# A change to a kernel

A Trainium2 kernel in Tile. Each change is traced through the code before it is run; then its result is given, and at the end why.

## The inputs

From the reference program:

~~~python
D_MODEL = 1024
BATCH = 1
SEQ = 512
DEPTH = 2
DEC_BATCH = 1
DEC_SEQ = 32
PAST_LEN = 512
CHUNK = 64
EPS = 1e-6
D_FF = 2816
PLE_DIM = 256
N_BRANCH = 4
BRANCH_WIDTH = D_MODEL // 2
POOL_WINDOWS = (2, 4, 8, 16)
POOL_GROUPS = len(POOL_WINDOWS)
POOL_GROUP_DIM = BRANCH_WIDTH // POOL_GROUPS
POOL_HIST = max(POOL_WINDOWS) - 1
SB_HEAD_DIM = 64
SB_HEADS = BRANCH_WIDTH // SB_HEAD_DIM
SB_WIDTH = SB_HEADS * SB_HEAD_DIM
SB_BLOCK = 128
GMLP_CHUNK = 128
GMLP_GROUPS = 4
GMLP_GROUP_DIM = BRANCH_WIDTH // GMLP_GROUPS
GLA_HEADS = 4
GLA_DK = BRANCH_WIDTH // (2 * GLA_HEADS)
GLA_DV = BRANCH_WIDTH // GLA_HEADS
GLA_GATE_RANK = 16
GLA_GATE_NORMALIZER = 16.0
IN_SPLITS = (BRANCH_WIDTH,
             SB_WIDTH, SB_WIDTH, SB_WIDTH,
             BRANCH_WIDTH, BRANCH_WIDTH,
             GLA_HEADS * GLA_DK, GLA_HEADS * GLA_DK,
             GLA_HEADS * GLA_DV, GLA_GATE_RANK,
             GLA_HEADS * GLA_DV,
             N_BRANCH * D_MODEL)
~~~

The reference program's inputs, by name, type and shape:

~~~text
x_prompt: float32 [1, 512, 1024]
x_sample: float32 [1, 32, 1024]
p_prompt: float32 [2, 1, 512, 256]
p_sample: float32 [2, 1, 32, 256]
cache_sb_k: float32 [2, 1, 512, 8, 64]
cache_sb_v: float32 [2, 1, 512, 8, 64]
state_pool: float32 [2, 1, 15, 512]
state_gla: float32 [2, 1, 4, 64, 128]
norm_ffn1: float32 [2, 1024]
ffn1_w1: float32 [2, 1024, 2816]
ffn1_w3: float32 [2, 1024, 2816]
ffn1_w2: float32 [2, 2816, 1024]
norm_mix: float32 [2, 1024]
w_in: float32 [2, 1024, 8720]
pool_w: float32 [2, 4, 128, 128]
pool_scale: float32 [2, 512]
sb_q_norm: float32 [2, 64]
sb_k_norm: float32 [2, 64]
gmlp_ws: float32 [2, 4, 128, 128]
gmlp_b: float32 [2, 4, 128]
gla_wa2: float32 [2, 16, 256]
gla_ba: float32 [2, 256]
gla_out_norm: float32 [2, 128]
w_branch: float32 [2, 4, 512, 1024]
w_out: float32 [2, 1024, 1024]
norm_ffn2: float32 [2, 1024]
ffn2_w1: float32 [2, 1024, 2816]
ffn2_w3: float32 [2, 1024, 2816]
ffn2_w2: float32 [2, 2816, 1024]
norm_ple: float32 [2, 1024]
ple_w_gate: float32 [2, 1024, 1024]
ple_w_proj: float32 [2, 256, 1024]
~~~

## The kernel

This version passes the check below. Parts that the changes do not touch are left out, as marked.

~~~python
from contextlib import ExitStack
import numpy as np
import concourse.bass as bass
import concourse.tile as tile
from concourse import mybir
from concourse._compat import with_exitstack
F32 = mybir.dt.float32
F32R = mybir.dt.float32r
BF16 = mybir.dt.bfloat16
U8 = mybir.dt.uint8
AF = mybir.ActivationFunctionType
ALU = mybir.AluOpType
D = 1024
S = 512
NS = 32
T = S + NS
HT = T // 2
DEPTH = 2
DFF = 2816
BW = 512
PLE = 256
EPS = 1e-6
GC = 0.7978845608028654
FF_PARTS = ((0, 8), (8, 8), (16, 6))
OFF = dict(xp=0, q=512, k=1024, v=1536, gu=2048, gv=2560, lq=3072, lk=3328, lv=3584,
           la=4096, lr=4112, g0=4624)
BRANCHES = (0, 2, 3, 1)
LEVELS = (32, 16, 8, 4, 2, 1)
TW = 320
RAW_BUFS, W_BUFS, S_BUFS, T_BUFS = 3, 6, 57, 14
# ... lines 31 to 64 left out
class Weights:
    def __init__(self, nc, raw_p, w_p):
        self.nc, self.raw_p, self.w_p = nc, raw_p, w_p
        self.chunks, self.jobs = [], []
        self.n_dma = self.n_split = self.live = 0
        self.raw_live = 0
        self.late = None
    def chunk(self, src, k0, nk, n0, ncols):
        step = max(1, 1024 // (nk * 128)) * 128
        hs = []
        for c in range(0, ncols, step):
            w = min(step, ncols - c)
            ck = dict(src=src, k0=k0, nk=nk, n0=n0 + c, n=w, left=1, raw=None, queued=False)
            job = dict(ck=ck, c=0, w=w, uses=2 * max(1, w // 128), hi=None, lo=None, queued=False)
            hs += [(job, o) for o in range(0, w, 128)]
        return hs
    def order(self, h):
        job = h[0]
        if not job["queued"]:
            job["queued"] = True
            self.jobs.append(job)
            if not job["ck"]["queued"]:
                job["ck"]["queued"] = True
                self.chunks.append(job["ck"])
    def load(self):
        while self.n_dma < len(self.chunks) and self.raw_live < RAW_BUFS:
            ck = self.chunks[self.n_dma]
            raw = self.raw_p.tile([128, ck["nk"], ck["n"]], F32, tag="raw", name="raw")
            src = ck["src"][ck["k0"] * 128:(ck["k0"] + ck["nk"]) * 128, ck["n0"]:ck["n0"] + ck["n"]]
            self.nc.sync.dma_start(out=raw, in_=src.rearrange("(k p) n -> p k n", p=128))
            ck["raw"] = raw
            self.raw_live += 1
            self.n_dma += 1
    def split_next(self, lower=None):
        job = self.jobs[self.n_split]
        self.n_split += 1
        ck = job["ck"]
        while ck["raw"] is None:
            self.load()
        w = job["w"]
        if w < 128:
            both = self.w_p.tile([128, ck["nk"], 2 * w], F32R, tag="hi", name="hi")
            hi, lo = both[:, :, 0:w], both[:, :, w:2 * w]
        else:
            both = hi = self.w_p.tile([128, ck["nk"], w], F32R, tag="hi", name="hi")
            lo = self.w_p.tile([128, ck["nk"], w], F32R, tag="lo", name="lo")
# ... lines 111 to 113 left out
        def low():
            (lower or self.nc.vector).tensor_tensor(out=lo, in0=src, in1=hi.bitcast(F32), op=ALU.subtract)
            ck["left"] -= 1
            if ck["left"] == 0:
                ck["raw"] = False
                self.raw_live -= 1
            self.load()
# ... lines 121 to 123 left out
    def finish(self):
        if self.late is not None:
            (_, low), self.late = self.late, None
            low()
    def pump(self, n=1):
        self.load()
        for _ in range(n):
            if self.n_split < len(self.jobs) and self.live < W_BUFS:
                self.split_next()
            else:
                self.finish()
    def get(self, h):
        job, o = h
        while job["hi"] is None:
            assert self.live < W_BUFS, "weight slots"
            self.split_next()
        if self.late is not None and self.late[0] is job:
            self.finish()
        return job["hi"], job["lo"], o
    def used(self, h):
        job = h[0]
        job["uses"] -= 1
        if job["uses"] == 0:
            self.live -= 1
@with_exitstack
def tile_encoder_step(ctx: ExitStack, tc: tile.TileContext, a, outs):
    nc = tc.nc
    (y_p, y_s, o_kp, o_vp, o_poolp, o_glap, o_ks, o_vs, o_pools, o_glas, o_gv) = outs
    cst = ctx.enter_context(tc.tile_pool(name="cst", bufs=1))
    lay = ctx.enter_context(tc.tile_pool(name="lay", bufs=2))
    raw_p = ctx.enter_context(tc.tile_pool(name="raw", bufs=RAW_BUFS))
    w_p = ctx.enter_context(tc.tile_pool(name="w", bufs=W_BUFS))
    s_p = ctx.enter_context(tc.tile_pool(name="s", bufs=S_BUFS))
    t_p = ctx.enter_context(tc.tile_pool(name="t", bufs=T_BUFS))
    ps_m = ctx.enter_context(tc.tile_pool(name="ps_m", bufs=4, space=bass.MemoryType.PSUM))
    ps_s = ctx.enter_context(tc.tile_pool(name="ps_s", bufs=4, space=bass.MemoryType.PSUM))
    park = tc.dram_tile([24, 128, T], F32, name="park")
    def st(name, dt=F32, w=T):
        return s_p.tile([128, w], dt, tag="S", name=name)
    def tt_(name="t", dt=F32, w=HT):
        return t_p.tile([128, TW], dt, tag="T", name=name)[:, 0:w]
    def pm():
        return ps_m.tile([128, HT], F32, tag="m", name="pm")
    side = dict(free=4)
    chains = []
    def ps1():
        side["free"] -= 1
        assert side["free"] >= 0
        return ps_s.tile([128, 512], F32, tag="s", name="ps")
    def rel(n=1):
        side["free"] += n
    def need(n):
        while side["free"] < n:
            yield "wait"
    def start(gen, front=False):
        c = dict(gen=gen, done=False)
        chains.insert(0, c) if front else chains.append(c)
        return c
    def step(c):
        try:
            return next(c["gen"]) != "wait"
        except StopIteration:
            c["done"] = True
            chains.remove(c)
            return True
    lead = []
    def tick(n=1):
        side["hot"] = False
        for c in lead:
            if not c["done"] and step(c):
                n -= 1
        if side["hot"]:
            return
        for c in [c for c in chains if c not in lead]:
            if n <= 0:
                break
            if not c["done"] and step(c):
                n -= 1
    def drain(c):
        while not c["done"]:
            if step(c):
                continue
            for x in list(chains):
                if x is not c and not x["done"]:
                    step(x)
    W = Weights(nc, raw_p, w_p)
    NCF = a["cf"].shape[1]
    ident = cst.tile([128, 128], F32, name="ident")
    m1024 = cst.tile([128, 128], F32, name="m1024")
    bd64 = cst.tile([128, 128], F32R, name="bd64")
    m128 = cst.tile([128, 128], F32R, name="m128")
    inv = cst.tile([128, 16], F32, name="inv")
    ntri = cst.tile([128, 128], F32R, name="ntri")
    nones = cst.tile([128, 128], F32R, name="nones")
    causal = cst.tile([128, 128], BF16, name="causal")
    causal_s = cst.tile([128, 64], BF16, name="causal_s")
    ident16 = cst.tile([128, 128], BF16, name="ident16")
    masks = cst.tile([128, 7, 128], U8, name="masks")
    one = cst.tile([128, 1], F32, name="one")
    eps = cst.tile([128, 1], F32, name="eps")
# ... lines 224 to 240 left out
    def ln_set():
        if not act["ln"]:
            nc.scalar.preload_act_table_set("natural_log_exp_and_others")
            act["ln"] = True
    def ln1p(out, x, p=128):
        ln_set()
        nc.scalar.activation(out, x, AF.Ln, bias=one[0:p], scale=1.0)
    def tanh(out, x, scale):
        act["ln"] = False
        nc.scalar.activation(out, x, AF.Tanh, scale=scale)
    def tanh_half(x, w=HT):
        t = tt_("sg")[:, 0:w]
        tanh(t, x, 0.5)
        return t
    def one_more_times(out, t, x):
        nc.vector.scalar_tensor_tensor(out=out, in0=t, scalar=1.0, in1=x, op0=ALU.add, op1=ALU.mult)
    late = []
    def settle():
        fs = list(late)
        late.clear()
        for f in fs:
            f()
    later = late.append
    def split_to(hi, lo, src, now=True):
        def low():
            nc.vector.tensor_tensor(out=lo, in0=src, in1=hi.bitcast(F32), op=ALU.subtract)
        nc.scalar.copy(hi, src)
        low() if now else later(low)
    def rsqrt_of(ps, r):
        ln_set()
        nc.scalar.activation(r, ps, AF.Ln, bias=eps, scale=1.0)
        nc.scalar.activation(r, r, AF.Exp, scale=-0.5)
    def mean(ps, weights, parts):
        for j, x in enumerate(parts):
            nc.tensor.matmul(ps, lhsT=weights, rhs=x, start=j == 0, stop=j == 1)
    def hs(h):
        return slice(h * HT, (h + 1) * HT)
    def mm(ps, wh, pairs, h, first=True, last=True):
        hi, lo, o = W.get(wh)
        n = len(pairs)
        for k, (xh, xl) in enumerate(pairs):
            for j, (w, x) in enumerate(((hi, xh), (hi, xl), (lo, xh))):
                nc.tensor.matmul(ps, lhsT=w[:, k, o:o + 128], rhs=x[:, hs(h)],
                                 start=first and k == 0 and j == 0, stop=last and k == n - 1 and j == 2)
        W.used(wh)
    def unit(fn, ticks=1, pump=1):
        W.pump(pump)
        settle()
        fn()
        tick(ticks)
    class Norm:
        def __init__(self, x, gain):
            self.x, self.gain = x, gain
            self.acc = self.r = None
            self.out = [None] * 8
        def update(self, m, h):
            s = hs(h)
            if self.out[m] is None:
                self.out[m] = (st(f"nh{m}", F32R), st(f"nl{m}", F32R))
            hi, lo = (p[:, s] for p in self.out[m])
            xs, g = self.x[m][:, s], self.gain[:, m:m + 1]
            nc.scalar.mul(hi, xs, g)
            later(lambda: nc.vector.scalar_tensor_tensor(out=lo, in0=xs, scalar=g, in1=hi.bitcast(F32),
                                                         op0=ALU.mult, op1=ALU.subtract))
            self.square(m, s)
        def square(self, m, s):
            xs = self.x[m][:, s]
            if self.acc is None:
                self.acc = st("acc")
            if m == 0:
                nc.scalar.square(self.acc[:, s], xs)
            else:
                q = tt_("sq")
                nc.scalar.square(q, xs)
                eng = nc.gpsimd if m < 7 else nc.vector
                eng.tensor_tensor(out=self.acc[:, s], in0=self.acc[:, s], in1=q, op=ALU.add)
        def stats(self):
            self.r = st("r")
            for h in (0, 1):
                assert side["free"] > 0
                ps = ps1()
                nc.tensor.matmul(ps[:, 0:HT], lhsT=m1024, rhs=self.acc[:, hs(h)], start=True, stop=True)
                rsqrt_of(ps[:, 0:HT], self.r[:, hs(h)])
                rel()
            self.acc = None
        def scale(self, ps, h):
            u = tt_("u")
            self.scale_to(u, ps, h)
            return u
        def scale_to(self, out, ps, h):
            nc.vector.tensor_tensor(out=out, in0=ps, in1=self.r[:, hs(h)], op=ALU.mult)
    def run_tail(n, fn, norm):
        order = [(m, h) for m in range(n - 2) for h in (0, 1)] + [(m, h) for h in (0, 1) for m in (n - 2, n - 1)]
        for m, h in order:
            unit(lambda: fn(m, h))
        if norm is not None:
            mid[:] = [0, norm.stats]
    mid = [0, None]
    def middle(place=0):
        if mid[1] is not None and mid[0] == place:
            f, mid[1] = mid[1], None
            f()
    plan = []
    for L in range(DEPTH):
# ... lines 345 to 362 left out
        def z_plan(key, off, n):
            w_in = a["w_in"][L]
            res = []
            c = off
            while c < off + n:
                w = min(256, off + n - c)
                res += W.chunk(w_in, 0, 8, c, w)
                c += w
            for x in res:
                W.order(x)
            pl[key] = res
# ... lines 374 to 405 left out
    def ffn(p, x, norm, nxt):
        p1, p3, p2 = p
        for part, (f0, nf) in enumerate(FF_PARTS):
            act = [None] * nf
            def f_unit(f, h):
# ... lines 411 to 417 left out
                mm(p_3, p3[f0 + f], norm.out, h)
                if mid[1] is not None:
                    middle(1)
                    u = norm.scale(p_1, h)
# ... lines 422 to 435 left out
            def d_unit(m, h):
                ps = pm()
                mm(ps, p2[part][m], act, h)
                nc.vector.scalar_tensor_tensor(out=x[m][:, hs(h)], in0=ps, scalar=0.25, in1=x[m][:, hs(h)],
                                               op0=ALU.mult, op1=ALU.add)
                if last:
                    nxt.update(m, h)
# ... lines 443 to 448 left out
    def col_vec(dst, src, n):
        nc.gpsimd.dma_start(out=dst, in_=src.rearrange("(k p) -> p k", p=128))
    def first_vector(L):
        v = dict(norm_ffn1=lay.tile([128, 8], F32, tag="norm_ffn1", name="norm_ffn1"))
        col_vec(v["norm_ffn1"], a["norm_ffn1"][L], 8)
        return v
    def layer_vectors(L, v):
        for nm in ("norm_mix", "norm_ffn2", "norm_ple"):
            v[nm] = lay.tile([128, 8], F32, tag=nm, name=nm)
            col_vec(v[nm], a[nm][L], 8)
        v["pool_scale"] = lay.tile([128, 4], F32, tag="pool_scale", name="pool_scale")
        col_vec(v["pool_scale"], a["pool_scale"][L], 4)
        for nm in ("sb_q_norm", "sb_k_norm"):
            v[nm] = lay.tile([128, 1], F32, tag=nm, name=nm)
            for j in (0, 64):
                nc.gpsimd.dma_start(out=v[nm][j:j + 64, :], in_=a[nm][L].rearrange("(p o) -> p o", o=1))
        v["on"] = lay.tile([128, 1], F32, tag="on", name="on")
        col_vec(v["on"], a["gla_out_norm"][L], 1)
        v["wa"] = lay.tile([33, 256], F32, tag="wa", name="wa")
# ... lines 468 to 499 left out
        ps = ps1()
        for g in range(4):
            nc.tensor.transpose(ps[:, g * 128:(g + 1) * 128], ws[:, g * 128:(g + 1) * 128], ident)
        nc.vector.tensor_copy(v["wm"], ps)
        rel()
    def transposed(src, dst, t0, n):
        yield from need(1)
        ps = ps1()
        for g, s in enumerate(src):
            nc.tensor.transpose(ps[0:n, g * 128:(g + 1) * 128], s[:, t0:t0 + n], ident)
        nc.scalar.copy(dst[0:n, 0:128 * len(src)], ps[0:n, 0:128 * len(src)])
        rel()
    def mixing(L, v, x, norm, nxt):
        pl = plan[L]
        def zs(key, epilogue, ticks=2):
            for i in range(len(pl[key])):
                for h in (0, 1):
                    def fn():
                        ps = pm()
                        mm(ps, pl[key][i], norm.out, h)
                        middle()
                        epilogue(i, h, ps)
                    unit(fn, ticks)
        start(mixing_vectors(L, v))
        xp = [st("xp") for _ in range(4)]
        def to(dst):
            return lambda i, h, ps: norm.scale_to(dst[i][:, hs(h)], ps, h)
        zs("xp", to(xp), 1)
        for m in range(8):
            nc.gpsimd.dma_start(out=park[m], in_=x[m])
            x[m] = None
        def pool_chain():
            hist = st("hist")
            nc.gpsimd.dma_start(out=hist[0:15, 0:512], in_=a["state_pool"][L, 0])
            yield
            yield from need(1)
            ps = ps1()
            hst = tt_("hst")[:, 0:64]
            for g in range(4):
                nc.tensor.transpose(ps[:, g * 16:g * 16 + 15], hist[0:15, g * 128:(g + 1) * 128], ident[0:15, 0:15])
            nc.vector.tensor_copy(hst.rearrange("p (g t) -> p g t", g=4)[:, :, 0:15],
                                  ps[:, 0:64].rearrange("p (g t) -> p g t", g=4)[:, :, 0:15])
            rel()
            yield
            tl = st("tl")
            yield from transposed(xp, tl, 480, 64)
            nc.gpsimd.dma_start(out=o_poolp[L, 0], in_=tl[17:32, 0:512])
            nc.gpsimd.dma_start(out=o_pools[L, 0], in_=tl[49:64, 0:512])
            yield
            for g in range(4):
                w = 2 << g
                e = [tt_("es"), tt_("es")]
                nc.vector.tensor_copy(e[0][:, 0:15], hst[:, g * 16:g * 16 + 15])
                nc.vector.tensor_copy(e[0][:, 15:47], xp[g][:, 512:544])
                cur, ce = xp[g], 0
                for j in range(g + 1):
                    d = 1 << j
                    nw = st("ws")
                    nc.vector.tensor_copy(nw[:, 0:d], cur[:, 0:d])
                    nc.vector.tensor_tensor(out=nw[:, d:512], in0=cur[:, d:512], in1=cur[:, 0:512 - d], op=ALU.add)
                    lo_ = 2 * d - 1
                    nc.vector.tensor_tensor(out=e[1 - ce][:, lo_:47], in0=e[ce][:, lo_:47],
                                            in1=e[ce][:, lo_ - d:47 - d], op=ALU.add)
                    cur, ce = nw, 1 - ce
                    if j % 2 == 1:
                        yield
                df = st("df")
                nc.vector.scalar_tensor_tensor(out=df[:, 0:512], in0=cur[:, 0:512], scalar=1.0 / w,
                                               in1=xp[g][:, 0:512], op0=ALU.mult, op1=ALU.subtract)
                nc.vector.tensor_tensor(out=df[:, 0:w - 1], in0=cur[:, 0:w - 1], in1=inv[:, 0:w - 1], op=ALU.mult)
                nc.vector.tensor_tensor(out=df[:, 0:w - 1], in0=df[:, 0:w - 1], in1=xp[g][:, 0:w - 1],
                                        op=ALU.subtract)
                nc.vector.scalar_tensor_tensor(out=df[:, 512:544], in0=e[ce][:, 15:47], scalar=1.0 / w,
                                               in1=xp[g][:, 512:544], op0=ALU.mult, op1=ALU.subtract)
                yield
                yield
                y = st("yq")
                for h in (0, 1):
                    yield from need(1)
                    ps = ps1()
                    nc.tensor.matmul(ps[:, 0:HT], lhsT=v["pool_w"][:, g, :], rhs=df[:, hs(h)], start=True, stop=True)
                    nc.scalar.mul(y[:, hs(h)], ps[:, 0:HT], v["pool_scale"][:, g:g + 1])
                    rel()
                    yield
                nc.gpsimd.dma_start(out=park[16 + g], in_=y)
                xp[g] = None
        c_pool = start(pool_chain())
        v["qg"] = lay.tile([128, 1], F32, tag="qg", name="qg")
        nc.vector.tensor_scalar(v["qg"], v["sb_q_norm"], 0.125, None, op0=ALU.mult)
        v["onh"] = lay.tile([128, 1], F32, tag="onh", name="onh")
        nc.vector.tensor_scalar(v["onh"], v["on"], 0.5, None, op0=ALU.mult)
        la = st("la")
        nc.vector.memset(la[32:33, :], 1.0)
        lq = [st("lq") for _ in range(2)]
        lk = [st("lk") for _ in range(2)]
        def la_unit(h):
            ps = pm()
            both, _, _ = W.get(pl["la"][0])
            for kt in range(8):
                for j in range(2):
                    nc.tensor.matmul(ps[0:32, :], lhsT=both[:, kt, :], rhs=norm.out[kt][j][:, hs(h)],
                                     start=kt == 0 and j == 0, stop=kt == 7 and j == 1)
            W.used(pl["la"][0])
            nc.vector.tensor_tensor(out=la[0:32, hs(h)], in0=ps[0:32, :], in1=norm.r[0:32, hs(h)], op=ALU.mult)
        for h in (0, 1):
            unit(lambda: la_unit(h), 1)
        zs("lq", lambda i, h, ps: nc.vector.scalar_tensor_tensor(out=lq[i][:, hs(h)], in0=ps, scalar=0.125,
                                                                 in1=norm.r[:, hs(h)], op0=ALU.mult, op1=ALU.mult))
        zs("lk", to(lk))
        lvT = [st("lvT") for _ in range(4)]
        zs("lv", to(lvT))
        lvt = [None] * 5
        o = []
        lrs = [None] * 4
        lr_done = []
        def uppers(x, h):
            return x.rearrange("p (b u h) -> p b u h", u=2, h=h)[:, :, 1, :]
        def gla_chain():
            o.extend(st("o") for _ in range(4))
            state = [None]
            lgs = [None] * 5
            def log_gates(i):
                t0 = i * 128
                n = 128 if i < 4 else 32
                lvt[i] = st("lvt")
                yield from transposed(lvT, lvt[i], t0, n)
                yield from need(1)
                ps = ps1()
                nc.tensor.matmul(ps[0:n, 0:256], lhsT=la[0:33, t0:t0 + n], rhs=v["wa"], start=True, stop=True)
                l = tt_("l")
                lsp = tt_("lsp")
                nc.scalar.activation(l[0:n, 0:256], ps[0:n, 0:256], AF.Abs)
                ln_set()
                nc.scalar.activation(l[0:n, 0:256], l[0:n, 0:256], AF.Exp, scale=-1.0)
                ln1p(l[0:n, 0:256], l[0:n, 0:256], n)
                nc.vector.scalar_tensor_tensor(out=lsp[0:n, 0:256], in0=ps[0:n, 0:256], scalar=0.0, in1=l[0:n, 0:256],
                                               op0=ALU.min, op1=ALU.subtract)
                rel()
                lg = st("lg", F32R)
                split_to(lg[0:n, 0:256], lg[0:n, 256:512], lsp[0:n, 0:256], False)
                lgs[i] = lg
            def states(i, n, nch, k2, bl, before, state):
                if i == 4:
                    state[0] = tt_("s0")[:, 0:256]
                    s3 = state[0].rearrange("p (f v) -> p f v", f=2)
                    for f in range(2):
                        nc.gpsimd.dma_start(out=s3[:, f, :],
                                            in_=a["state_gla"][L, 0, 2 * f:2 * f + 2].rearrange("h k v -> (h k) v"))
                for c in range(nch):
                    cn = min(64, n)
                    yield from need(1)
                    ps = ps1()
                    ts = slice(c * 64, c * 64 + cn)
                    for f in range(2):
                        for hh in range(2):
                            nc.tensor.matmul(ps[hh * 64:hh * 64 + 64, f * 128:(f + 1) * 128],
                                             lhsT=k2[ts, f * 128 + hh * 64:f * 128 + hh * 64 + 64],
                                             rhs=lvt[i][ts, f * 256 + hh * 128:f * 256 + hh * 128 + 128],
                                             start=True, stop=True)
                    before.append(state[0])
                    new = tt_("st")[:, 0:256]
                    if state[0] is None:
                        nc.vector.tensor_copy(new, ps[:, 0:256])
                    else:
                        for f in range(2):
                            cs = slice(f * 128, (f + 1) * 128)
                            nc.vector.scalar_tensor_tensor(out=new[:, cs], in0=state[0][:, cs], scalar=bl[f][:, c:c + 1],
                                                           in1=ps[:, cs], op0=ALU.mult, op1=ALU.add)
                    rel()
                    state[0] = new
            yield from log_gates(0)
            yield
            for i in range(5):
                t0 = i * 128
                n = 128 if i < 4 else 32
                yield
                settle()
                lg = lgs[i]
                qe, ke, bl = [], [], []
                for f in range(2):
                    for half in range(2):
                        yield from need(1)
                        ps = ps1()
                        for j in range(2):
                            nc.tensor.matmul(ps[:, 0:4 * n],
                                             lhsT=lg[0:n, j * 256 + f * 128:j * 256 + (f + 1) * 128],
                                             rhs=v["blk"][half][0:n, :, 0:n],
                                             start=j == 0, stop=j == 1)
                        e = st("e")
                        nc.scalar.activation(e[:, 0:4 * n], ps[:, 0:4 * n], AF.Exp)
                        rel()
                        e3 = e[:, 0:4 * n].rearrange("p (l t) -> p l t", l=4)
                        q_, k_ = st("qe"), st("ke")
                        nc.gpsimd.memset(q_[:, 0:4 * n], 0.0)
                        nl = 4 if half == 0 else 3
                        k3 = k_[:, 0:nl * n].rearrange("p (l t) -> p l t", l=nl)
                        if half == 0:
                            qd = [q_[:, l * n:(l + 1) * n].rearrange("p (e t) -> p e t", e=2) for l in range(4)]
                        else:
                            qd = [q_[:, 0:2 * n].rearrange("p (e t) -> p e t", e=2)]
                            qd += [q_[:, l * n:(l + 1) * n].rearrange("p (e t) -> p e t", e=2) for l in (2, 3)]
                            bl.append(tt_("bl"))
                        def decay(f=f, half=half, e3=e3, qd=qd, k3=k3, nl=nl):
                            ks = lk[f][:, t0:t0 + n].rearrange("p (o t) -> p o t", o=1).to_broadcast([128, nl, n])
                            nc.gpsimd.tensor_tensor(out=k3, in0=e3[:, half:half + nl], in1=ks, op=ALU.mult)
                            for e_ in range(2):
                                r = slice(e_ * 64, e_ * 64 + 64)
                                qs = lq[f][r, t0:t0 + n]
                                for l, q2 in enumerate(qd):
                                    h = (LEVELS[0:4], (0,) + LEVELS[4:6])[half][l]
                                    if 2 * h > n:
                                        continue
                                    if h:
                                        nc.vector.tensor_tensor(out=q2[r, e_].rearrange("p (b h) -> p b h", h=h),
                                                                in0=uppers(e3[r, l], h), in1=uppers(qs, h), op=ALU.mult)
                                    else:
                                        nc.vector.tensor_tensor(out=q2[r, e_], in0=e3[r, l], in1=qs, op=ALU.mult)
                            if half == 1:
                                for c in range(2 if i < 4 else 1):
                                    ce = min(64 * c + 63, n - 1)
                                    nc.vector.tensor_copy(bl[f][:, c:c + 1], e3[:, 0, ce:ce + 1])
                        later(decay)
                        qe.append(qd)
                        ke.append(k3)
                    yield
                yield
                lg = lgs[i] = None
                settle()
                yield
                k2 = tt_("k2")
                yield from need(1)
                ps = ps1()
                for f in range(2):
                    nc.tensor.transpose(ps[0:n, f * 128:(f + 1) * 128], ke[2 * f + 1][:, 2, :], ident)
                nc.scalar.copy(k2[0:n, 0:256], ps[0:n, 0:256])
                rel()
                att = st("att")
                nc.vector.memset(att[0:n, 0:4 * n], 0.0)
                att3 = att[0:n, 0:4 * n].rearrange("p (h t) -> p h t", h=4)
                before = []
                nch = 2 if i < 4 else 1
                def scores(group):
                    yield from need(2)
                    banks = (ps1(), ps1())
                    group = [lv for lv in group if 2 * LEVELS[lv] <= n]
                    for j, lv in enumerate(group):
                        for f in range(2):
                            kk, qq = (ke[2 * f][:, lv], qe[2 * f][lv]) if lv < 4 else \
                                (ke[2 * f + 1][:, lv - 4], qe[2 * f + 1][lv - 3])
                            nc.tensor.matmul(banks[f][0:n, j * n:(j + 1) * n], lhsT=kk, rhs=qq, start=True, stop=True)
                    for j, lv in enumerate(group):
                        h = LEVELS[lv]
                        nb = n // (2 * h)
                        mk = uppers(masks[0:n, lv, 0:n], h).rearrange("p (o b) h -> p o b h", o=1)
                        for f in range(2):
                            dst = att3[:, 2 * f:2 * f + 2, :].rearrange("p e (b u h) -> p e b u h", u=2, h=h)
                            src = banks[f][0:n, j * n:(j + 1) * n].rearrange("p (e b h) -> p e b h", e=2, h=h)
                            nc.vector.copy_predicated(dst[:, :, :, 1, :], mk.to_broadcast([n, 2, nb, h]), src)
                    rel(2)
                yield from scores((0, 1, 2, 3))
                yield
                yield from states(i, n, nch, k2, bl, before, state)
                yield from scores((4, 5))
                yield
                yield from need(2)
                banks = (ps1(), ps1())
                for f in range(2):
                    for e_ in range(2):
                        r = slice(e_ * 64, e_ * 64 + 64)
                        nc.tensor.matmul(banks[e_][0:n, f * n:(f + 1) * n], lhsT=lk[f][r, t0:t0 + n],
                                         rhs=lq[f][r, t0:t0 + n], start=True, stop=True)
                mk = masks[0:n, 6:7, 0:n].to_broadcast([n, 2, n])
                for e_ in range(2):
                    nc.vector.copy_predicated(att3[:, e_::2, :], mk,
                                              banks[e_][0:n, 0:2 * n].rearrange("p (f t) -> p f t", f=2))
                rel(2)
                if i < 4:
                    yield from log_gates(i + 1)
                yield
                yield from need(2)
                banks = (ps1(), ps1())
                live = [c for c in range(nch) if before[c] is not None]
                cn = min(64, n)
                for h in range(4):
                    f, e_ = h // 2, h % 2
                    nc.tensor.matmul(banks[f][:, e_ * n:(e_ + 1) * n], lhsT=lvt[i][0:n, h * 128:(h + 1) * 128],
                                     rhs=att3[:, h, :], start=e_ == 0, stop=not live and e_ == 1)
                for c in live:
                    for f in range(2):
                        out = banks[f][:, 0:2 * n].rearrange("p (e t) -> p e t", e=2)[:, :, c * 64:c * 64 + cn]
                        nc.tensor.matmul(out, lhsT=before[c][:, f * 128:(f + 1) * 128],
                                         rhs=qe[2 * f + 1][0][:, :, c * 64:c * 64 + cn],
                                         start=False, stop=c == live[-1])
                for h in range(4):
                    f, e_ = h // 2, h % 2
                    nc.scalar.copy(o[h][:, t0:t0 + n], banks[f][:, e_ * n:(e_ + 1) * n])
                rel(2)
                if i >= 3:
                    dst = (o_glap if i == 3 else o_glas)[L, 0]
                    s3 = state[0].rearrange("p (f v) -> p f v", f=2)
                    for f in range(2):
                        nc.gpsimd.dma_start(out=dst[2 * f:2 * f + 2].rearrange("h k v -> (h k) v"), in_=s3[:, f, :])
                lvt[i] = None
            yield
            lvT.clear()
            lq.clear()
            lk.clear()
            yield from gla_finish()
        def gla_finish():
            while not lr_done:
                yield "wait"
            sq = None
            for h in range(5):
                old = sq
                if h < 4:
                    t = st("sq")
                    nc.scalar.square(t, o[h])
                    sq = (st("sqh", F32R), st("sql", F32R))
                    split_to(sq[0], sq[1], t, False)
                if h > 0:
                    g = h - 1
                    yield from need(2)
                    settle()
                    pss = (ps1(), ps1())
                    for hf in (0, 1):
                        mean(pss[hf][:, 0:HT], m128, [p[:, hs(hf)] for p in old])
                    rs = [tt_("r") for _ in pss]
                    for ps, r in zip(pss, rs):
                        rsqrt_of(ps[:, 0:HT], r)
                    rel(2)
                    def end(g=g, rs=rs):
                        for hf in (0, 1):
                            nc.vector.scalar_tensor_tensor(out=o[g][:, hs(hf)], in0=o[g][:, hs(hf)], scalar=v["onh"],
                                                           in1=rs[hf], op0=ALU.mult, op1=ALU.mult)
                        nc.vector.tensor_tensor(out=o[g], in0=o[g], in1=lrs[g], op=ALU.mult)
                        lrs[g] = None
                        nc.gpsimd.dma_start(out=park[12 + g], in_=o[g])
                        o[g] = None
                    later(end)
                yield
                yield
            settle()
        c_gla = start(gla_chain())
        def gelu_to(dst):
            def ep(i, h, ps):
                u = norm.scale(ps, h)
                t = tt_("ge")
                nc.scalar.activation(t, u, AF.Square, scale=0.044715 ** 0.5)
                def inner():
                    one_more_times(t, t, u)
                    tanh(t, t, GC)
                    nc.scalar.mul(u, u, 0.5)
                    later(lambda: one_more_times(dst[i][:, hs(h)], t, u))
                later(inner)
            return ep
        gv = [st("gv") for _ in range(4)]
        zs("gv", gelu_to(gv))
        gvt = [None] * 5
        def gvt_chain():
            for i in range(5):
                n = 128 if i < 4 else 32
                gvt[i] = st("gvt")
                yield from transposed(gv, gvt[i], i * 128, n)
                yield
            nc.gpsimd.dma_start(out=o_gv[L, 0], in_=gvt[4][0:32, 0:512])
            gv.clear()
        c_gvt = start(gvt_chain())
        gu = [st("gu") for _ in range(4)]
        zs("gu", gelu_to(gu))
        def gmlp_chain():
            drain_to = c_gvt
            while not drain_to["done"]:
                yield "wait"
            for g in range(4):
                yield from need(2)
                ps, p2 = ps1(), ps1()
                for i in range(4):
                    nc.tensor.matmul(ps[:, i * 128:(i + 1) * 128], lhsT=gvt[i][:, g * 128:(g + 1) * 128],
                                     rhs=v["wm"][:, g * 128:(g + 1) * 128], start=True, stop=True)
                nc.tensor.matmul(p2[:, 0:32], lhsT=gvt[4][0:32, g * 128:(g + 1) * 128],
                                 rhs=v["wm"][0:32, g * 128:g * 128 + 32], start=True, stop=True)
                t = st("sg")
                b3 = v["bs"][:, g * 128:(g + 1) * 128].rearrange("p (o t) -> p o t", o=1).to_broadcast([128, 4, 128])
                nc.vector.tensor_tensor(out=t[:, 0:512].rearrange("p (n t) -> p n t", n=4),
                                        in0=ps.rearrange("p (n t) -> p n t", n=4), in1=b3, op=ALU.add)
                nc.vector.tensor_tensor(out=t[:, 512:544], in0=p2[:, 0:32], in1=v["bs"][:, g * 128:g * 128 + 32],
                                        op=ALU.add)
                rel(2)
                nc.vector.tensor_tensor(out=t, in0=t, in1=gu[g], op=ALU.mult)
                nc.gpsimd.dma_start(out=park[8 + g], in_=t)
                gu[g] = None
                yield
            for i in range(5):
                gvt[i] = None
        c_gmlp = start(gmlp_chain())
        def lr_ep(i, h, ps):
            if lrs[i] is None:
                lrs[i] = st("lrs")
            u = norm.scale(ps, h)
            t = tanh_half(u)
            later(lambda: one_more_times(lrs[i][:, hs(h)], t, u))
        zs("lr", lr_ep)
        lr_done.append(True)
        q = [st("q") for _ in range(4)]
        k = [st("k") for _ in range(4)]
        def qk_ep(dst, gain):
            def ep(i, h, ps):
                d = dst[i][:, hs(h)]
                norm.scale_to(d, ps, h)
                sq = []
                def square():
                    t, hi, lo = tt_("sq"), tt_("sqh", F32R), tt_("sql", F32R)
                    nc.scalar.square(t, d)
                    split_to(hi, lo, t, False)
                    sq.extend((hi, lo))
                later(square)
                def post():
                    while not sq:
                        yield "wait"
                    yield "wait"
                    yield "wait"
                    yield from need(1)
                    settle()
                    p = ps1()
                    mean(p[:, 0:HT], bd64, sq)
                    r = tt_("r")
                    rsqrt_of(p[:, 0:HT], r)
                    rel()
                    later(lambda: nc.vector.scalar_tensor_tensor(out=d, in0=d, scalar=gain, in1=r,
                                                                 op0=ALU.mult, op1=ALU.mult))
                qk_posts.append(start(post(), front=True))
            return ep
        qk_posts = []
        zs("q", qk_ep(q, v["qg"]), 3)
        zs("k", qk_ep(k, v["sb_k_norm"]), 3)
        def kout_chain():
            for i in range(5):
                n = 128 if i < 4 else 32
                kt = st("kt")
                yield from transposed(k, kt, i * 128, n)
                dst = o_kp[L, 0, i * 128:i * 128 + n] if i < 4 else o_ks[L, 0]
                nc.gpsimd.dma_start(out=dst.rearrange("t h d -> t (h d)"), in_=kt[0:n, 0:512])
                yield
        vT = [st("vT") for _ in range(4)]
        c_kout = start(kout_chain())
        zs("v", to(vT))
        for c in qk_posts:
            drain(c)
        vt = [None] * 5
        def vt_chain():
            for i in range(5):
                t0 = i * 128 if i < 4 else 416
                vt[i] = st("vt")
                yield from transposed(vT, vt[i], t0, 128)
                if i < 4:
                    nc.gpsimd.dma_start(out=o_vp[L, 0, t0:t0 + 128].rearrange("t h d -> t (h d)"), in_=vt[i][:, 0:512])
                else:
                    nc.gpsimd.dma_start(out=o_vs[L, 0].rearrange("t h d -> t (h d)"), in_=vt[i][96:128, 0:512])
                yield
            vT.clear()
        y_sb = [None] * 4
        class Softplus:
            def __init__(self, z, w, alloc):
                self.z, self.w, self.alloc, self.done = z, w, alloc, False
                self.l = alloc("spl", F32, w)[:, 0:w]
                later(lambda: nc.vector.scalar_tensor_tensor(out=self.l, in0=z, scalar=-1.0, in1=z,
                                                             op0=ALU.mult, op1=ALU.max))
            def outer(self):
                nc.vector.scalar_tensor_tensor(out=self.l, in0=self.z, scalar=0.0, in1=self.l,
                                               op0=ALU.max, op1=ALU.add)
                self.done = True
            def split(self):
                hi, lo = self.alloc("sph", F32R, self.w), self.alloc("spo", F32R, self.w)
                split_to(hi[:, 0:self.w], lo[:, 0:self.w], self.l, False)
                self.l = None
                return hi, lo
        log_jobs = []
        def run_logs():
            ln_set()
            for j in log_jobs:
                nc.scalar.activation(j.l, j.l, AF.Exp, scale=-1.0)
            for j in log_jobs:
                ln1p(j.l, j.l)
                later(j.outer)
            log_jobs.clear()
        BANK = ((0, 0), (1, 0), (2, 0), (1, 384))
        WID = (512, 512, 256)
        def sb_sample():
            def past(name, f):
                t = st("past")
                nc.gpsimd.dma_start(out=t[:, 0:512].rearrange("p (b c) -> p b c", b=4),
                                    in_=a[name][L, 0, :, 2 * f:2 * f + 2, :].rearrange("(b p) h d -> p b (h d)", p=128))
                return t
            nxt_kr = past("cache_sb_k", 0)
            yield
            yield
            for f in range(4):
                while q[f] is None:
                    yield "wait"
                kr = nxt_kr
                qb = tt_("qb")[:, 0:64]
                nc.vector.memset(qb, 0.0)
                for hh in range(2):
                    nc.vector.tensor_copy(qb[hh * 64:hh * 64 + 64, hh * 32:hh * 32 + 32],
                                          q[f][hh * 64:hh * 64 + 64, 512:544])
                yield
                yield from need(1)
                ps = ps1()
                for b in range(4):
                    nc.tensor.transpose(ps[:, b * 128:(b + 1) * 128], kr[:, b * 128:(b + 1) * 128], ident)
                nc.scalar.copy(kr[:, 0:512], ps)
                rel()
                yield
                yield from need(1)
                z = ps1()
                for b in range(5):
                    lhs = kr[:, b * 128:(b + 1) * 128] if b < 4 else k[f][:, 416:544]
                    nc.tensor.matmul(z[:, b * 64:(b + 1) * 64], lhsT=lhs, rhs=qb, start=b == 0, stop=False)
                nc.tensor.matmul(z[:, 256:320], lhsT=ident16, rhs=causal_s, start=False, stop=True)
                w = tt_("aw", F32, 320)
                nc.scalar.copy(w, z[:, 0:320])
                rel()
                kr = None
                vr = past("cache_sb_v", f)
                nxt_kr = past("cache_sb_k", f + 1) if f < 3 else None
                sp = Softplus(w, 320, tt_)
                log_jobs.append(sp)
                yield
                while not sp.done:
                    if c_sb["done"]:
                        settle()
                        run_logs()
                        settle()
                    yield "wait"
                yield
                hi, lo = sp.split()
                sp = None
                yield
                settle()
                yield from need(1)
                z = ps1()
                for j, s_ in enumerate((hi, lo)):
                    nc.tensor.matmul(z[:, 0:320], lhsT=ntri, rhs=s_[:, 0:320], start=j == 0, stop=False)
                    for b in range(1, 5):
                        src = s_[:, b * 64:(b + 1) * 64].rearrange("p (o t) -> p o t", o=1).to_broadcast([128, b, 64])
                        nc.tensor.matmul(z[:, 0:b * 64], lhsT=nones, rhs=src, start=False, stop=j == 1 and b == 4)
                nc.vector.tensor_tensor(out=w, in0=w, in1=z[:, 0:320], op=ALU.add)
                rel()
                later(lambda w=w: nc.scalar.activation(w, w, AF.Exp))
                yield
                settle()
                yield from need(1)
                ps = ps1()
                for b in range(5):
                    lhs = vr[:, b * 128:(b + 1) * 128] if b < 4 else vt[4][:, f * 128:(f + 1) * 128]
                    nc.tensor.matmul(ps[:, 0:64], lhsT=lhs, rhs=w[:, b * 64:(b + 1) * 64], start=b == 0, stop=b == 4)
                for hh in range(2):
                    nc.vector.tensor_copy(y_smp[hh * 64:hh * 64 + 64, f * 32:f * 32 + 32],
                                          ps[hh * 64:hh * 64 + 64, hh * 32:hh * 32 + 32])
                rel()
                yield
        def sb_prompt():
            last = [None]
            store = (st, st, tt_)
            def weighted():
                h, aw = last
                if h == 0:
                    drain(c_vt)
                f, hh = h // 2, h % 2
                ra, rb = slice(hh * 64, hh * 64 + 64), slice(64 - hh * 64, 128 - hh * 64)
                ps = ps1()
                for b in range(4):
                    n, c = BANK[b]
                    vv = vt[b][:, h * 64:(h + 1) * 64]
                    if b < 3:
                        nc.tensor.matmul(ps[ra, b * 128:384], lhsT=vv, rhs=aw[n][:, c:c + 384 - b * 128],
                                         start=b == 0, stop=b == 2)
                    c += 128 * (3 - b)
                    nc.tensor.matmul(ps[rb, 384:512], lhsT=vv, rhs=aw[n][:, c:c + 128], start=b == 0, stop=b == 3)
                nc.scalar.copy(y_sb[f][ra, 0:384], ps[ra, 0:384])
                nc.scalar.copy(y_sb[f][ra, 384:512], ps[rb, 384:512])
                rel()
            stacks = {}
            def stack(h):
                f, hh = h // 2, h % 2
                r, o = slice(hh * 64, hh * 64 + 64), slice(64 - hh * 64, 128 - hh * 64)
                kk, qq, ql = st("kk", F32R), st("qq", F32R), st("ql", F32R)
                ks, qs = k[f][r, 0:512], q[f][r, 0:512]
                nc.scalar.copy(kk[r, 0:512], ks)
                nc.scalar.copy(qq[r, 0:512], qs)
                nc.scalar.copy(qq[o, 0:512], qs)
                def low():
                    nc.vector.tensor_tensor(out=kk[o, 0:512], in0=ks, in1=kk[r, 0:512].bitcast(F32), op=ALU.subtract)
                    for p in (r, o):
                        nc.vector.tensor_tensor(out=ql[p, 0:512], in0=qs, in1=qq[r, 0:512].bitcast(F32),
                                                op=ALU.subtract)
# ... lines 1096 to 1165 left out
                def weigh(aw):
                    for t in aw:
                        nc.scalar.activation(t, t, AF.Exp)
# ... lines 1169 to 1186 left out
        lead.append(c_sb)
        ready = {0: c_pool, 2: c_gmlp, 3: c_gla, }
        parked = {0: 16, 2: 8, 3: 12}
        ys = {}
        def reload(b):
            if b == 1:
                drain(c_sb)
                drain(c_sbs)
                for f in range(4):
                    nc.vector.tensor_copy(y_sb[f][:, 512:544], y_smp[:, f * 32:(f + 1) * 32])
                ys[b] = y_sb
                return
            drain(ready[b])
            ys[b] = [st("yp") for _ in range(4)]
            for f in range(4):
                nc.scalar.dma_start(out=ys[b][f], in_=park[parked[b] + f])
        def pairs(b):
            for f in range(4):
                p = (st("yh", F32R), st("yl", F32R))
                split_to(p[0], p[1], ys[b][f])
                ys[b][f] = p
# ... lines 1208 to 1210 left out
        def gate_unit(u):
            i, b, m, h = seq[u]
            pg = pm()
            mm(pg, gts[i * 8 + m], norm.out, h)
            t = norm.scale(pg, h)
            tanh(t, t, 0.5)
            gate[u] = t
# ... lines 1218 to 1255 left out
        def o_unit(m, h):
            ps = pm()
            mm(ps, pl["w_out"][m], mpair, h)
            nc.vector.scalar_tensor_tensor(out=x[m][:, hs(h)], in0=ps, scalar=0.5, in1=x[m][:, hs(h)],
                                           op0=ALU.mult, op1=ALU.add)
            nxt.update(m, h)
        run_tail(8, o_unit, nxt)
    def ple(L, v, x, norm, nxt):
        pg_w, pp_w = plan[L]["ple"]
        fin = nxt is None
        def fn(m, h):
            pg, pp = pm(), pm()
            mm(pg, pg_w[m], norm.out, h)
            middle()
            t = norm.scale(pg, h)
            tanh(t, t, 0.5)
            mm(pp, pp_w[m], ppair, h)
            one_more_times(t, t, pp)
            nc.vector.scalar_tensor_tensor(out=x[m][:, hs(h)], in0=t, scalar=0.5, in1=x[m][:, hs(h)],
                                           op0=ALU.mult, op1=ALU.add)
            if not fin:
                nxt.update(m, h)
        if not fin:
            run_tail(8, fn, nxt)
            return
# ... lines 1281 to 1290 left out
    def store_y(x, tiles, half):
        for i in tiles:
            n = 128 if i < 4 else 32
            t = st("yt")
            yield from transposed(x[half * 4:half * 4 + 4], t, i * 128, n)
            dst = y_p[0, i * 128:i * 128 + n] if i < 4 else y_s[0]
            nc.sync.dma_start(out=dst[:, half * 512:(half + 1) * 512], in_=t[0:n, 0:512])
            yield
    ppair = []
    def p_chain(L):
        def dst(f, ps, p2):
            p = (st("ph", F32R), st("pl", F32R))
            t = st("pt")
            nc.scalar.copy(t[:, 0:512], ps)
            nc.scalar.copy(t[:, 512:544], p2[:, 0:32])
            split_to(p[0], p[1], t)
            ppair.append(p)
# ... lines 1308 to 1346 left out
        def sum_squares(c):
            junk = st("junk")
            for t, n, j in [(tok[b][c], 128, 4 * c + b) for b in range(4)] + [(toks[c], 32, 8 + c)]:
                t, out, acc = t[0:n, 0:512], junk[0:n, 0:512], sums[0:n, j:j + 1]
                if c == 0:
                    nc.vector.scalar_tensor_tensor(out=out, in0=t, scalar=1.0, in1=t, op0=ALU.mult, op1=ALU.mult,
                                                   accum_out=acc)
                else:
                    nc.scalar.activation(out, t, AF.Square, accum_out=acc)
# ... lines 1356 to 1411 left out
_INS = ['x_prompt', 'x_sample', 'p_prompt', 'p_sample', 'cache_sb_k', 'cache_sb_v', 'state_pool', 'state_gla',
# ... lines 1413 to 1415 left out
_OUTS = [((1, 512, 1024), 'float32'), ((1, 32, 1024), 'float32'),
# ... lines 1417 to 1420 left out
def kernel(**inputs):
# ... lines 1422 to 1430 left out
    for name, arr in feed.items():
        arrays[f"in_{name}_dram"] = arr
        args[name] = nc.dram_tensor(f"in_{name}_dram", arr.shape, _mybir.dt.from_np(arr.dtype), kind="ExternalInput").ap()
    outs = []
    for i, (shape, dtype) in enumerate(_OUTS):
        dt = _mybir.dt.from_np(_np.dtype(dtype))
        outs.append(nc.dram_tensor(f"out_{i}_dram", shape, dt, kind="ExternalOutput").ap())
# ... lines 1438 to 1442 left out
~~~

## The check

Each version is built for the chip and then run in the instruction-level simulator with its race detector on. The run must end, and the outputs must be finite and agree with the reference within bounds. A version can fail by a data race, a semaphore race, a deadlock, NaN or inf, wrong values, a read of memory that it has not written, or a refusal by the build. The simulator fills memory that was never written with NaN and refuses most reads of bytes that still belong to an earlier tile. Tile gives a tile its slot at its first write; tiles of one tag take their slots in the order in which the code first writes them, while other ready work may be reordered; a deadlock over slots is found when the kernel is built. The race detector takes semaphore waits and drains, with what follows from them, as order. Queue order serves between TensorE's matmuls and transposes, except in the row-tile case below; on another engine it does not order a compute instruction's write after an earlier compute instruction's read, whatever the distance. It also counts as data races, when nothing orders them, two engines on one PSUM bank and 32-partition quadrant, reads included; two matmuls from different row tiles of one tiling mode into one bank and quadrant; and two Pool instructions in which different Q7 cores both read or both write the same 16 partitions, the cores being counted from each operand's start partition. A wait on an engine's compute instruction covers its earlier compute instructions. Most reads of SBUF or PSUM bytes last written under another tensor's name are refused, padding included.

## Change 1, to the kernel above

~~~diff
--- before.py
+++ after.py
@@ -667,6 +667,8 @@
                                                            in1=ps[:, cs], op0=ALU.mult, op1=ALU.add)
                     rel()
                     state[0] = new
+            while not c_pool["done"]:
+                yield "wait"
             yield from log_gates(0)
             yield
             for i in range(5):
@@ -721,11 +723,10 @@
                         later(decay)
                         qe.append(qd)
                         ke.append(k3)
-                    yield
+                        yield
                 yield
                 lg = lgs[i] = None
                 settle()
-                yield
                 k2 = tt_("k2")
                 yield from need(1)
                 ps = ps1()
@@ -916,7 +917,6 @@
                 def post():
                     while not sq:
                         yield "wait"
-                    yield "wait"
                     yield "wait"
                     yield from need(1)
                     settle()
~~~

### Trace

1. Hunks in order.
 - Hunk 1: `gla_chain` polls `c_pool["done"]` before its first `log_gates(0)`. This touches emission order and the lifetimes of tag `S` tiles (`lvT`, `lq`, `lk`, `la`, `o`).
 - Hunk 2: the yield after each `f` moves inside `half`, and the yield after `settle()` goes. This touches `e`, `qe`, `ke`, `bl`.
 - Hunk 3: `post` loses one `"wait"`. This touches `sq`, `sqh`, `sql`, `r` (tag `T`) and `ps1`.

2. Can the poll spin for ever? `c_pool = start(pool_chain())` runs before `c_gla = start(gla_chain())`, so the name is bound. `pool_chain` waits only through `need(1)`, and each printed side bank is returned by `rel` in the step that takes it. `drain` steps the other chains when one says wait. No Python cycle forms.

3. Does `decay` see the right data after hunk 2? It binds `f, half, e3, qd, k3, nl` as defaults. `t0`, `n` and `i` stay fixed until the `settle()` before `k2`. That `settle()` emits the last `decay` before `nc.tensor.transpose(... ke[2 * f + 1][:, 2, :], ident)`, so Tile tracks the write before the read. The removed yield carried no wait.

4. Does `mean(p[:, 0:HT], bd64, sq)` still follow the write of `lo`? `square` puts `low` on `late`, and `sq` is filled after that. `post` calls `settle()` before `mean`, which emits any pending `low`. Removing a wait leaves fewer `T` triples alive.

5. Could `kout_chain` read `k` before its gain? With one wait, the post of k unit 7 runs in the first `v` tick and its gain is emitted at the second. Each tick of 2 goes first to a post and then to the GLA chain, which precedes `kout_chain`. From the third `v` unit all gains are out, earlier than before. Closed by `start(post(), front=True)` and the still unfinished GLA chain.

6. How late does GLA become? `pool_chain` has 3 + 4 + 5 + 5 + 6 = 23 yields, so 24 steps. The units la, lq, lk, lv give 2 + 4 + 4 + 8 = 18 ticks, so about 6 steps remain at `gv`, more if `mixing_vectors` is still running. `mixing_vectors` takes the two `la` ticks, so GLA really starts near the eighth `gv` tick, about 7 ticks late.

7. Steps per block: before, 1 + 2 + 1 + 1 + 1 + 1 + 1 = 8; now 1 + 4 + 1 + 1 + 1 + 1 = 9. Five blocks need 45 instead of 40. `lvT.clear()` comes around GLA step 48 instead of 43.

8. Ticks from `gv` through `k` are 8 + 8 + 8 + 8 + 8 = 40, and `v` adds 8. Before: about 48 GLA steps by the end of `v`, so all blocks were finished and `lvT`, `lq`, `lk` gone near the third `v` unit. Now: about 41 steps, with block 4 in its middle.

9. Does tag `S` (57 slots) still hold? At the seventh `v` unit: `norm.out` 16 and `r` 1, `o` 4, `lrs` 4, `q` 4, `k` 4, `vT` 4 make 37. Late GLA adds `lq` 2, `lk` 2, `lvT` 4, `lvt` 1, `lg` 1, `qe` 4, `ke` 4 and one `e`: 19, giving 56. `kt` makes 57. Before, `lq`, `lk`, `lvT` and the block tiles were gone; `gla_finish` holds up to 6, about 43.

10. Next come `vt` (5), `y_sb` (4), the stack tiles `kk`, `qq`, `ql` (3), `past` tiles and softplus tiles from `st`. `vT` returns 4 only after the transposes for all `vt`. `lead.append(c_sb)` puts the stick-breaking chain first, and `if side["hot"]: return` can starve GLA. Demand passes 57 while `qe`, `ke`, `lvT` still await readers emitted later.

11. Can reordering rescue it? The readers of `ke` write scores into `att`, itself a tag `S` tile first written after the blocked ones. Tiles of one tag are first written in code order, so `att` waits behind the blocked tile, which waits for `ke`: a cycle over slots found at build.

12. Parts of `stack`, `sb_prompt`, `mixing_vectors` and the lines after `weigh` are left out, so the exact peak and any drain of `c_gla` there are unknown. The PSUM, semaphore and operand forms printed are unchanged.

13. Weighing: values and ordering close at steps 3 to 5. The remaining fault is slot exhaustion of tag `S`, estimated from the printed counts and dependent on hidden lines. The forecast is a deadlock over slots, with moderate confidence.

Verdict before the run: it deadlocks (chance of passing: 40 in 100).

### Result

The version deadlocked.

~~~text
DeadlockException: Deadlock detected!
Tile raw_8415 (needed by I-8416, InstDMACopy from kernel.py::94) is waiting for a slot of tag 'raw' (without tag= or offset=, a tile's tag is its name) of pool 'raw' (bufs=3); all of that tag's slots are held by raw_8029, raw_8127, raw_8262.
Tile ql_8240 (needed by I-8265, InstTensorTensor from kernel.py::1094) is waiting for a slot of tag 'S' of pool 's' (bufs=57); all of that tag's slots are held by e_8255, k_6788, k_6789, ke_8063, ke_8115, ke_8169, kk_8238, lk_4922, lk_4923, lq_4920, lq_4921, lrs_6361, lrs_6492, lrs_6618, lrs_6720, lvt_7949, nh0_4213, nh1_4268, nh2_4326, nh3_4384, nh4_4442, nh5_4500, nh6_4558, nh7_4588, nl0_4214, nl1_4269, nl2_4327, nl3_4385, nl4_4443, nl5_4501, nl6_4559, nl7_4589, o_5573, o_5574, o_5575, o_5576, q_6784, q_6785, qe_8062, qe_8114, qe_8168, qe_8257, qq_8239, r_4682, vT_7737, vT_7738, vT_7739, vT_ [cut]
If the tiles on a line above must be live at the same time, raise bufs= for their tag or give some of them another tag.
  line 1438, in kernel: with _tile.TileContext(nc) as tc:
~~~

## Trying a fix

Step 10 found this: ql_8240, third tile of stack, finds tag S's 57 slots taken by kk_8238, qq_8239 and GLA's qe_8257, e_8255, ke_8063. The poll of c_pool delayed GLA; its working tiles must retire before stack. The holder list is cut.

~~~diff
--- before.py
+++ after.py
@@ -946,4 +946,5 @@
         for c in qk_posts:
             drain(c)
+        drain(c_gla)
         vt = [None] * 5
         def vt_chain():
~~~

Code up to the end of zs("v") is emitted as before. The drain then finishes the GLA blocks and gla_finish, with lr_done already set, before stick-breaking starts. Block 4 beside norm.out, r, o, lrs, q, k and vT needs about 53 S slots, under 57. Afterwards at least 21 printed holders are gone. The risk is a left-out line that changes this count, or a slot cycle already present inside the v units. It is probably small. Chance of passing: 84 in 100.

The patched version passed the check.

The patched version passed; it was not run on a chip. The patch cures the fault, keeps all three hunks and gives up GLA's overlap with stick-breaking. The cause blames "The poll of c_pool" alone, but step 7's 9 steps a block also delay GLA. "must retire before stack" is too strong for `o` and `lrs`; ending the block would free its tiles. Removing the poll is another place, untested.

## Why change 1 failed

The rule that decides the case is that tiles of one tag get their slots in the order in which the code first writes them.

The trace and the tries leave out what closes the cycle. The current `e` is freed by the fourth `decay`, which also first writes the fourth `ke`. Both were created after the stack's tiles, so `later` puts that `decay` behind the stack's deferred `low()`, and the fourth `ke` queues behind `ql`, which waits for a slot. The line that defers `low` is left out, but the message bears it out: the write of `ql`, I-8265, is numbered after `e_8255` and `qe_8257`, and only three `ke` tiles hold slots. The wait of the `raw` tile is likely a consequence.

Two hunks bring GLA there: the poll starts it about 7 ticks late, and the moved `yield` adds a step per block net of the removed one. The block is likely i = 4: `lvT` holds no slot, and its last reads are in `log_gates(4)`.

Before the change the blocks ended inside the `v` units, by step 8's count. No wait protected `stack`; the tick count did.

On a chip. The build stops while the instructions are being ordered, so no program exists and nothing reaches a chip.

The trace in hindsight. The forecast was right. Steps 6 to 8 decided it.

Step 9 is false in "`lvT` 4": by its own step 8 block 4 is running, and `log_gates(4)`, the last reader of `lvT`, is emitted in block 3. Its 19 is thus 15, its 56 is 52, and `kt` makes 53, not 57. Step 10 repeats the slip in "`lvT` still await readers".

Step 11 has the right rule, but `att` lies further on; the fourth `ke` blocks first. The readers of `ke` are also misnamed: they are matmuls and transposes that write PSUM, and only `copy_predicated` carries the scores into `att`.

Step 10's starvation through `hot` rested on left-out lines, as did the peak in step 12. The failing run settles that the S tag runs out, not that starvation had a part in it.

Step 5 does not say whether "k unit 7" counts from 0 or from 1. Counted from 1, it is exact. For the last k unit everything is one tick later: at that unit's own tick the post finds `sq` empty, in the first `v` tick it spends its one remaining wait, and it runs in the second, so its gain is out by the `settle()` of the third `v` unit. The step's conclusion from the third unit on stands either way. The patched version passed with all three hunks in place, which agrees with steps 3 to 5 on ordering, though no run tested a hunk alone.

To carry over. When a change adds yields to, or delays, a chain that shares a slot tag with later chains, recount its steps against the ticks available and sum the tiles still awaiting a reader when the next chain allocates. Count a tile as free after its last emitted access, and check whether that instruction itself first writes a tile of the same tag.
